# A change to a kernel

A Trainium2 kernel in Tile. Each change is traced through the code before it is run; then its result is given, and at the end why.

## The inputs

From the reference program:

~~~python
D_MODEL = 1024
BATCH = 1
SEQ = 256
DEPTH = 2
DN_HEADS = 8
DN_DK = 64
DN_DV = 64
DN_CHUNK = 64
CONV_W = 4
DN_QKV = DN_HEADS * (2 * DN_DK + DN_DV)
NSA_HEADS = 8
NSA_GROUPS = 2
NSA_HPG = NSA_HEADS // NSA_GROUPS
NSA_DH = 64
CMP_LEN = 32
CMP_STRIDE = 16
SEL_LEN = 64
SEL_TOP = 16
WINDOW = 512
NSA_Q_BLOCK = 64
ROPE_THETA = 10000.0
FFN_DIM = 3584
N_EXPERTS = 8
TOP_K = 2
EPS = 1e-6
NEG = -1e30
FORCE = 1e6
SPLIT_SIZES = (
    DN_QKV,
    DN_HEADS * DN_DV,
    DN_HEADS,
    DN_HEADS,
    NSA_HEADS * NSA_DH,
    NSA_GROUPS * NSA_DH,
    NSA_GROUPS * NSA_DH,
    NSA_GROUPS * NSA_DH,
    NSA_GROUPS * NSA_DH,
    NSA_GROUPS * NSA_DH,
    NSA_GROUPS * NSA_DH,
    3 * NSA_HEADS,
    2 * D_MODEL,
)
P_IN = sum(SPLIT_SIZES)
kernel_name = 'hybrid_deltanet_nsa_moe_adaln_trunk'
~~~

The reference program's inputs, by name, type and shape:

~~~text
x: float32 [1, 256, 1024]
c: float32 [1, 1024]
positions: int32 [1, 256]
w_ada: float32 [2, 1024, 6144]
b_ada: float32 [2, 6144]
norm_mix: float32 [2, 1024]
norm_ffn: float32 [2, 1024]
w_in: float32 [2, 1024, 5416]
conv_w: float32 [2, 4, 1536]
a_log: float32 [2, 8]
dt_bias: float32 [2, 8]
dn_norm: float32 [2, 64]
cmp_pos: float32 [2, 2, 32, 64]
w_cmp1: float32 [2, 2, 2048, 64]
w_cmp2: float32 [2, 2, 64, 64]
q_norm: float32 [2, 64]
k_norm: float32 [2, 3, 64]
w_oa: float32 [2, 512, 1024]
w_ob: float32 [2, 512, 1024]
w_out: float32 [2, 1024, 1024]
w1_dense: float32 [1, 1024, 3584]
w3_dense: float32 [1, 1024, 3584]
w2_dense: float32 [1, 3584, 1024]
w_router: float32 [1, 1024, 8]
w1_moe: float32 [1, 8, 1024, 3584]
w3_moe: float32 [1, 8, 1024, 3584]
w2_moe: float32 [1, 8, 3584, 1024]
~~~

## The kernel

This version passes the check below. Parts that the changes do not touch are left out, as marked.

~~~python
import math
from contextlib import ExitStack
import numpy as np
import concourse.bass as bass
import concourse.tile as tile
from concourse import mybir
F32 = mybir.dt.float32
F32R = mybir.dt.float32r
I32 = mybir.dt.int32
AF = mybir.ActivationFunctionType
OP = mybir.AluOpType
AX = mybir.AxisListType
P = 128
D = 1024
KT = 8
RAWS = 4
SPL = 3
SPLM = 1
RAWM = 2
QTAG = (("pj", "dn", "ns"), ("dn", "ns", "pj"))
NPE = (4, 4, 0, 2)
S = 256
NT = 2
PIN = 5416
FF = 3584
NE = 8
EPS = 1e-6
NEG = -1e30
MAGIC = 1597463007.0
BIGR = 12582912.0
O_Z, O_B, O_MG = 1536, 2048, 3368
NSA_W = O_MG - O_B
C_B, C_A, C_Q, C_CK, C_CV, C_SK, C_SV, C_WK, C_WV, C_NG = 0, 8, 16, 528, 656, 784, 912, 1040, 1168, 1296
# ... lines 34 to 40 left out
    ex = (np.arange(0, 64, 2, dtype=np.float32) / np.float32(64)).astype(np.float32)
# ... lines 42 to 53 left out
    sel = np.zeros((P, P), np.float32)
# ... lines 55 to 68 left out
    off, cur = {}, 0
# ... lines 70 to 73 left out
_, COFF = const_table()
NCONST = sum(n for _, n in COFF.values())
def trunk(ctx, tc, A, out, dbg=None, stop=None):
    nc = tc.nc
    dbg = dbg or (lambda name, ap: None)
    pool = lambda name, bufs=1, **k: ctx.enter_context(tc.tile_pool(name=name, bufs=bufs, **k))
    cst = pool("cst")
    raws = pool("raws")
    spl = pool("spl")
    act = pool("act")
    big = pool("big")
    BIG = ("L0", "L0b", "L1", "qk", "ge", "mg0")
    NSA = ("mt", "UU", "taba", "tabb", "tabca", "tabcb", "kT", "zb", "kd", "pr", "pT")
    cur = {}
    def bank(tag, name="ps"):
        if tag == "mi":
            seq["mi"] = seq.get("mi", -1) + 1
            tag = ("no", "pj", "pj")[seq["mi"] % 3]
        return cur["psum"].tile([P, 512], F32, tag=tag, name=name, bufs=cur["bufs"][tag])
    def psum_pool(name, **bufs):
        assert sum(bufs.values()) == 8
        es_ = ExitStack()
        cur["psum"] = es_.enter_context(tc.tile_pool(name=name, bufs=1, space=bass.MemoryType.PSUM))
        cur["bufs"] = bufs
        return es_
    mm = nc.tensor.matmul
    V, SC, G = nc.vector, nc.scalar, nc.gpsimd
    ct = cst.tile([P, NCONST], F32, name="ct")
    NC0 = 2 * P + 64
    nc.scalar.dma_start(ct[:, 0:NC0], A["consts"][:, 0:NC0])
    C = {k: ct[:, o:o + n] for k, (o, n) in COFF.items()}
    ident = C["ident"]
    ones = C["ones"]
    def tr(out_, in_, k=P):
        return nc.tensor.transpose(out_, in_, ident[:k, :k])
    def bc(ap, shape):
        return ap.to_broadcast(shape)
    def rsq(src, n, scale, name, post):
        ha = cst.tile([P, n], F32, tag=f"rsq_a{n}", name=name + "a", bufs=2)
        y = cst.tile([P, n], F32, tag=f"rsq_y{n}", name=name + "y", bufs=2)
        u = cst.tile([P, n], F32, tag=f"rsq_u{n}", name=name + "u", bufs=2)
# ... lines 115 to 117 left out
        V.tensor_scalar(u.bitcast(I32), ha.bitcast(I32), 1, None, op0=OP.logical_shift_right)
        V.tensor_scalar(y.bitcast(I32), u.bitcast(I32), -1.0, MAGIC - 2.0 ** 22, op0=OP.mult, op1=OP.add)
        V.tensor_tensor(u, y, y, op=OP.mult)
        V.scalar_tensor_tensor(u, u, -1.0, ha, op0=OP.mult, op1=OP.mult)
        V.scalar_tensor_tensor(u, u, 5.0 / 3, u, op0=OP.add, op1=OP.mult)
        V.scalar_tensor_tensor(y, u, 1.25, y, op0=OP.add, op1=OP.mult)
        V.tensor_tensor(u, y, y, op=OP.mult)
        V.scalar_tensor_tensor(u, u, -2.25, ha, op0=OP.mult, op1=OP.mult)
        V.scalar_tensor_tensor(y, u, 1.5, y, op0=OP.add, op1=OP.mult)
# ... lines 127 to 130 left out
    ini = es0.enter_context(tc.tile_pool(name="init", bufs=1))
    r1 = ini.tile([P, P], F32, name="r1")
    r2 = ini.tile([P, P], F32, name="r2")
    r3 = ini.tile([P, P], F32, name="r3")
    rc = ini.tile([8, P], F32, name="rc")
    xtok = ini.tile([P, NT, D], F32, name="xtok")
# ... lines 137 to 143 left out
    posi = cst.tile([P, 3], I32, name="posi")
    vb = cst.tile([P, 2, 272], F32, name="vb")
    V.memset(posi, 0)
    manual = ExitStack()
    manual.enter_context(tc.manual_schedule(engines={mybir.EngineType.PE, mybir.EngineType.DVE, mybir.EngineType.SP}))
    ps1 = psum_pool("psum", dn=3, ns=2, no=1, pj=2)
    cols = cst.tile([P, 3, P], F32, name="cols")
    pt = bank("dn", "pcol")
    cact = cst.tile([P, 8], F32, name="cact")
    tr(pt[:, 0:8], rc, 8)
    SC.activation(cact, pt[:, 0:8], AF.Exp, scale=-1.0)
    V.tensor_scalar(cact, cact, 1.0, None, op0=OP.add)
# ... lines 156 to 163 left out
    xT = cst.tile([P, KT, S], F32, name="xT")
    acc = act.tile([P, NT, D], F32, tag="acc", name="acc")
    wr = cst.tile([P, KT, NE], F32, name="wr")
    def slot_raw(name):
        more = cur.get("raw") or []
        i = seq["load"] = seq.get("load", -1) + 1
        i %= RAWS + len(more)
        if i < RAWS:
            return raws.tile([P, 2048], F32, tag="raw", name=name, bufs=RAWS)
        pl_, tag = more[i - RAWS]
        return pl_.tile([P, 2048], F32, tag=tag, name=name, bufs=1)
    def load(src, k, n, name, per=0):
        per = per or min(k, 2048 // n // 4 * 4)
        rs = []
        for k0 in range(0, k, per):
            r = slot_raw(name)
            m = min(per, k - k0)
            r = r[:, :m * n].rearrange("p (k n) -> p k n", k=m)
            nc.sync.dma_start(r, src[:, k0:k0 + m])
            rs.append(r)
        return lambda k_, n_=None: rs[k_ // per][:, k_ % per] if n_ is None else rs[k_ // per][:, k_ % per:k_ % per + n_]
    seq = {"split": 0}
    def split(src, shape, name):
        i = seq["split"]
        seq["split"] += 1
        extra = cur.get("spl")
        if extra is not None and i % (SPL + SPLM) >= SPL:
            pl_, tag, n = extra, "2", SPLM
        else:
            pl_, tag, n = spl, "", SPL
        hi = pl_.tile([P, 1072], F32R, tag="hi" + tag, name=name + "h", bufs=n)
        lo = pl_.tile([P, 1072], F32R, tag="lo" + tag, name=name + "l", bufs=n)
        n = int(np.prod(shape))
        hi, lo = hi[:, :n], lo[:, :n]
        if len(shape) == 2:
            hi = hi.rearrange("p (a b) -> p a b", a=shape[0])
            lo = lo.rearrange("p (a b) -> p a b", a=shape[0])
        SC.activation(hi, src, AF.Copy)
        eng = cur.get("lo") or (G if extra is not None and i % 4 == 0 else V)
        cur["last"] = eng.tensor_tensor(lo, src, hi.bitcast(F32), op=OP.subtract).ins
        return hi, lo
    def mm3(o, w, x, start, stop):
        mm(o, w[0], x[0], start=start, stop=False, skip_group_check=True)
        mm(o, w[0], x[1], start=False, stop=False, skip_group_check=True)
        mm(o, w[1], x[0], start=False, stop=stop, skip_group_check=True)
    modc = [cst.tile([P, 48], F32, name=f"modc{l}") for l in range(2)]
    pend = []
    def ada(l, o, tag="pj", npe=0, turn=False):
        w = load(A["w_ada"][l][:, o:o + 512].rearrange("(k p) n -> p k n", p=P), KT, 512, f"ada{l}_{o}")
        acc = cur["tmp"].tile([P, 512], F32, tag="adacc", name=f"adacc{l}_{o}", bufs=2)
# ... lines 214 to 223 left out
    def flush():
# ... lines 225 to 231 left out
        if turn:
            red = cst.tile([P, 16], F32, tag="red", name="red", bufs=2)
            for i in range(2):
                tt = cur["tmp"].tile([P, S], F32, tag="ht", name="adat", bufs=3)
# ... lines 236 to 244 left out
    def norm_start(name, tag="dn", gather=False):
        pss = bank(tag, "pss")
        kept = []
        def add(k):
            sq = cur["tmp"].tile([P, S], F32, tag="ht", name=name + "s", bufs=3)
# ... lines 250 to 263 left out
    def norm_scale(sums, name):
        return rsq(sums[:, 0:NT], 2, 1.0 / D, name + "r", None)
    def norm_bc(r, tag="dn"):
        pb = bank(tag, "pb")
        for t in range(NT):
            tr(pb[:, t * P:(t + 1) * P], bc(r[:, t:t + 1], [P, P]))
        return pb
    def norm_mod(l, which, name, pb, part=None):
        sh, sc_ = (0, 8) if which == 0 else (24, 32)
        w = (n_mix if which == 0 else n_ffn)[:, l * 8:l * 8 + 8]
        if not part:
            cur["am"] = cst.tile([P, 8], F32, tag="am", name=name + "am", bufs=2)
            cur["hx"] = (act.tile([P, KT, S], F32R, tag="hh", name=name + "h"),
                         act.tile([P, KT, S], F32R, tag="hl", name=name + "l"))
        am = cur["am"]
        hh, hl = cur["hx"]
# ... lines 280 to 283 left out
        for k in (*ks, None):
            if k is not None:
                s_ = modc[l][:, sh + k:sh + k + 1]
                f = cur["tmp"].tile([P, S], F32, tag="ht", name=name + "f", bufs=3)
# ... lines 288 to 293 left out
        return hh, hl
    def chunk_b(raw, x, c0=0, kk=KT, tag="pj", pb=None, ks=None):
        pb = bank(tag, "pj") if pb is None else pb
        for k4 in ks or range(0, kk, 4):
            hi, lo = split(raw(k4, 4)[:, :, c0:c0 + 256], (4, 256), "w")
            for k in range(4):
                for j in range(2):
                    c = slice(j * P, (j + 1) * P)
                    mm3(pb[:, j * S:(j + 1) * S], (hi[:, k, c], lo[:, k, c]), (x[0][:, k4 + k], x[1][:, k4 + k]),
                        start=(k4 + k == 0 and j == 0), stop=k4 + k == kk - 1)
        return pb
    def chunk_t(pb, raw, x, n, ks):
        for k4 in ks:
            hi, lo = split(raw(k4, 4), (4, n), "wn")
            for k in range(4):
                kt = k4 + k
                for t in range(NT):
                    s = slice(t * P, (t + 1) * P)
                    o = pb[t][:, 0:n]
                    mm(o, x[0][:, kt, s], hi[:, k], start=kt == 0, stop=False)
                    mm(o, x[0][:, kt, s], lo[:, k], start=False, stop=False)
                    mm(o, x[1][:, kt, s], hi[:, k], start=False, stop=kt == KT - 1)
    def win_cols(l, c0, n, k0=0):
        f = load(A["w_in"][l][k0 * P:, c0:c0 + n].rearrange("(k p) n -> p k n", p=P), KT - k0, n, f"win{l}_{c0}")
        return lambda k_, n_=None: f(k_ - k0, n_)
    def win_half(l, c0, n):
        return load(A["w_in"][l][0:D // 2, c0:c0 + n].rearrange("(k p) n -> p k n", p=P), 4, n, f"win{l}_{c0}")
    cs = cst.tile([P, 2, 3, 32], F32, name="cs")
    csf = cs.rearrange("p a t n -> p (a t n)")
    lg = csf[:, 0:24].rearrange("p (t e) -> p t e", e=8)
    before = csf[:, 24:88].rearrange("p (e o) -> p e o", e=8)
    gfr = (ct[:, COFF["los"][0]:COFF["los"][0] + 512], vb.rearrange("p l n -> p (l n)")[:, 0:512])
    def tables():
        posf = cst.tile([P, 3], F32, name="posf")
        G.tensor_copy(posf, posi)
        at = cur["tmp"].tile([P, 288], F32, tag="ang", name="ang")
# ... lines 330 to 333 left out
        G.tensor_scalar(tq, tq, BIGR, None, op0=OP.add)
        G.tensor_scalar(tq, tq, -BIGR, None, op0=OP.add)
        rest = 2 * math.pi
# ... lines 337 to 349 left out
        G.tensor_tensor(ang, ang, tq, op=OP.subtract)
        G.tensor_scalar(cs[:, 0], ang, pi_lo, -pi_lo, op0=OP.min, op1=OP.max)
        SC.activation(cs, cs, AF.Sin)
    def rope_tabs(l, mp):
        ta = mp.tile([P, NT, 3, 64], F32, tag="taba", name=f"taba{l}")
        tb = mp.tile([P, NT, 3, 64], F32, tag="tabb", name=f"tabb{l}")
        tca = mp.tile([P, 64], F32, tag="tabca", name=f"tabca{l}")
        tcb = mp.tile([P, 64], F32, tag="tabcb", name=f"tabcb{l}")
        def mk(a, b, w, t):
            for h in range(2):
                G.tensor_tensor(a[:, h * 32:h * 32 + 32], w[:, h * 32:h * 32 + 32], cs[:, 0, t], op=OP.mult)
                G.tensor_tensor(b[:, h * 32:h * 32 + 32], w[:, 32 - h * 32:64 - h * 32], cs[:, 1, t], op=OP.mult)
            G.tensor_scalar(b[:, 0:32], b[:, 0:32], -1.0, None, op0=OP.mult)
# ... lines 363 to 367 left out
    def mixer(l, hx, mp, late, begun=()):
        rd = lambda c0, n: win_cols(l, c0, n)
        es_ = ExitStack()
        mq = es_.enter_context(tc.tile_pool(name="nsa", bufs=1, side="right"))
        T = lambda shape, name, bufs=1, tag=None: (
            big if (tag or name) in BIG else mq if (tag or name) in NSA else mp).tile(
# ... lines 374 to 379 left out
        npk = T([P, NT, 536], "npk")
        def proj(dst, c0, n):
            o0 = O_B + c0 + {id(npb): 0, id(npc): C_CK, id(npk): C_SK}[id(dst)]
            half = o0 in begun
            pb = begun[o0] if half else [bank("pj", "pn") for _ in range(NT)]
            with tc.issue_after(cur["normed"]) if half else ExitStack():
                chunk_t(pb, win_cols(l, o0, n, 4 if half else 0), hx, n, (4,) if half else (0, 4))
            for t in range(NT):
                if dst is npc:
                    for d in range(2):
                        SC.activation(dst[:, t, :, d], pb[t][:, 0:n].rearrange("p (a d) -> p a d", a=4), AF.Copy)
                else:
                    SC.activation(dst[:, t, c0:c0 + n], pb[t][:, 0:n], AF.Copy)
        K_SV, K_WK, K_WV, K_NG = C_SV - C_SK, C_WK - C_SK, C_WV - C_SK, C_NG - C_SK
        proj(npb, 0, 264)
        sg = T([P, NT, 32], "sg")
        def sigm(d, src):
            SC.activation(d, src, AF.Exp, scale=-1.0)
            V.tensor_scalar(d, d, 1.0, None, op0=OP.add)
            V.reciprocal(d, d)
# ... lines 400 to 407 left out
        V.tensor_scalar(ym, ya, 0.0, None, op0=OP.max)
        V.scalar_tensor_tensor(ye, ya, -1.0, ya, op0=OP.mult, op1=OP.min)
        SC.activation(ye, ye, AF.Exp)
        V.tensor_scalar(ya, ye, 2.0, None, op0=OP.add)
        V.reciprocal(ya, ya)
        V.tensor_tensor(ye, ye, ya, op=OP.mult)
        V.tensor_tensor(ya, ye, ye, op=OP.mult)
# ... lines 415 to 417 left out
        V.scalar_tensor_tensor(gg, gg, 1.0, ye, op0=OP.add, op1=OP.mult)
        V.scalar_tensor_tensor(gg, gg, 2.0, ym, op0=OP.mult, op1=OP.add)
# ... lines 420 to 425 left out
        qk = T([P, 2, 4, S], "qk")
# ... lines 427 to 467 left out
        for a8 in range(2):
            w1s = []
            for kv in range(2):
                w1 = cur["tmp"].tile([P, 512], F32, tag="adacc", name=f"wc1{l}{kv}{a8}", bufs=2)
# ... lines 472 to 557 left out
        for s, src in ((1, kf), (0, qf)):
            for b in range(4):
                sq = cur["tmp"].tile([P, S], F32, tag="ht", name="sq", bufs=3)
# ... lines 561 to 577 left out
        X = bv
        kb = T([P, 4, S], "kb")
        masks = mq.tile([P, 2, P], F32R, tag="masks", name=f"masks{l}")
# ... lines 581 to 591 left out
        L0 = [T([P, 4, 2, S], n_) for n_ in ("L0", "L0b")]
        L1 = T([P, 8, 2, P], "L1")
        UU = T([P, 3, 16, 16], "UU")
# ... lines 595 to 597 left out
        LT = lambda t, hs_: L0[hs_.start // 4][:, :, 0, 0:P] if t == 0 else L1[:, hs_, 0]
# ... lines 599 to 664 left out
        py = bank("dn", "py")
# ... lines 666 to 671 left out
        V.tensor_tensor(T32, T32, v16(p2), op=OP.subtract)
# ... lines 673 to 678 left out
        py = bank("dn", "py")
# ... lines 680 to 690 left out
        W = T([P, 8, 64], "W", tag="cx")
# ... lines 692 to 712 left out
        of = T([P, 4, S], "of", tag="kb")
# ... lines 714 to 724 left out
        for b in range(4):
            sq = cur["tmp"].tile([P, S], F32, tag="ht", name="sq", bufs=3)
# ... lines 727 to 731 left out
        V.tensor_tensor(rr, rq, rq, op=OP.mult)
        V.tensor_tensor(rr, rr, pq[:, 0:16].rearrange("p (t h) -> p t h", t=NT), op=OP.mult)
        ro = rsq(rr.rearrange("p t h -> p (t h)"), 16, 1.0 / 64, f"ro{l}", 0.5).rearrange("p (t h) -> p t h", t=NT)
        V.tensor_tensor(rr, rq, ro, op=OP.mult)
# ... lines 736 to 827 left out
        bh = mp.tile([P, 4, S], F32R, tag="qT", name=f"obh{l}")
        bl = mp.tile([P, 4, S], F32R, tag="npk", name=f"obl{l}")
        SC.activation(bh, ob, AF.Copy)
        V.tensor_tensor(bl, ob, bh.bitcast(F32), op=OP.subtract)
        es_.close()
        if l:
            early.append(es1.enter_context(tc.tile_pool(name="early", bufs=1, side="right")))
        def gates(half):
            m_ = T([P, KT, S], f"mg{half}", tag="ge" if half else None)
            for c in range(2):
                raw = rd(O_MG + half * D + c * 512, 512)
                for b in range(0, 4, 2):
                    SC.activation(m_[:, c * 4 + b:c * 4 + b + 2], v2(chunk_b(raw, hx, b * P)), AF.Tanh, scale=0.5)
                late(half * 3 + c)
            return m_
# ... lines 843 to 858 left out
        raw = rd(O_Z, 512)
        xhl = big.tile([P, 2, 4, S], F32R, tag="qk", name=f"oa{l}")
# ... lines 861 to 873 left out
        yh = act.tile([P, KT, S], F32R, tag="hh", name=f"yh{l}")
        yl = act.tile([P, KT, S], F32R, tag="hl", name=f"yl{l}")
# ... lines 876 to 880 left out
        if l:
# ... lines 882 to 888 left out
            am = cst.tile([P, 8], F32, tag="am", name="am", bufs=2)
# ... lines 890 to 915 left out
        def part(k):
            mm(pl[0:8, 0:S], wam[:, k], xT[:, k], start=k == 0, stop=k == KT - 1, skip_group_check=True)
        with tc.manual_schedule(engines={mybir.EngineType.PE}):
# ... lines 919 to 938 left out
    def dense(hx, mp):
        py = [bank(t, "py") for t in ("dn", "dn", "dn", "no")]
        v2 = lambda ps_: ps_.rearrange("p (j s) -> p j s", j=2)
        more = [(0, 5120), (0, 5632)] + [(1, 512 * i) for i in range(12)]
        def up(c):
            cw = slice(c * 256, (c + 1) * 256)
            r1_ = load(A["w1_dense"][0][:, cw].rearrange("(k p) n -> p k n", p=P), KT, 256, f"w1_{c}")
            r3_ = load(A["w3_dense"][0][:, cw].rearrange("(k p) n -> p k n", p=P), KT, 256, f"w3_{c}")
            return [chunk_b(r_, hx) for r_ in (r1_, r3_)]
        def mid(pb):
            u = mp.tile([P, 2, S], F32, tag="mt", name="u", bufs=2)
            uh = mp.tile([P, 2, S], F32R, tag="pr", name="uh", bufs=2)
            ul = mp.tile([P, 2, S], F32R, tag="pT", name="ul", bufs=2)
            SC.activation(u, v2(pb[0]), AF.Silu)
            V.tensor_tensor(u, u, v2(pb[1]), op=OP.mult)
            SC.activation(uh, u, AF.Copy)
            V.tensor_tensor(ul, u, uh.bitcast(F32), op=OP.subtract)
            return uh, ul
        def down(c, uh, ul):
            r2_ = load(A["w2_dense"][0][c * 256:c * 256 + 256].rearrange("(j p) n -> p j n", p=P), 2, D, f"w2_{c}", 2)
            for j in range(2):
                hi, lo = split(r2_(j), (D,), "w2")
                for k in range(KT):
                    kc = slice(k * P, k * P + P)
                    mm3(py[k // 2][:, (k % 2) * S:(k % 2) * S + S], (hi[:, kc], lo[:, kc]), (uh[:, j], ul[:, j]),
                        start=(c == 0 and j == 0 and k % 2 == 0), stop=(c == 13 and j == 1))
# ... lines 965 to 980 left out
    def moe(mp, lg, rf, px, am, manual):
        T = lambda shape, name, dt=F32, bufs=1, tag=None: mp.tile(shape, dt, tag=tag or name, name=name, bufs=bufs)
        v4 = lambda ps_: ps_.rearrange("p (n i) -> p n i", n=4)
        W1, W3, W2 = (A[n][0] for n in ("w1_moe", "w3_moe", "w2_moe"))
        rank = T([P, NT, 8], "rank")
        sel = T([P, NT, 8], "sel")
        cmp_ = T([P, NT, 8, 8], "cmp", bufs=2, tag="u")
        eq = T([P, NT, 8, 8], "eq", bufs=2, tag="u")
        own, other = bc(lg[:, :, :, None], [P, NT, 8, 8]), bc(lg[:, :, None, :], [P, NT, 8, 8])
        V.tensor_tensor(eq, own, other, op=OP.is_equal)
        V.tensor_tensor(cmp_, own, other, op=OP.is_lt)
        V.tensor_tensor(eq, eq, bc(before[:, None], [P, NT, 8, 8]), op=OP.mult)
        V.tensor_tensor(cmp_, cmp_, eq, op=OP.add)
        V.tensor_reduce(rank, cmp_, axis=AX.X, op=OP.add)
        V.tensor_scalar(sel, rank, 2.0, None, op0=OP.is_lt)
        def one_hot(slot_e, small=False):
            oneh = T([P, NT, P], "oneh")
            for t in range(NT):
                if small:
                    V.tensor_scalar(oneh[:, t].rearrange("p (a i) -> p a i", a=2), bc(C["iota1"][:, None, 0:64], [P, 2, 64]),
                                    slot_e[:, t:t + 1], None, op0=OP.is_equal)
                else:
                    V.tensor_scalar(oneh[:, t], C["iota1"], slot_e[:, t:t + 1], None, op0=OP.is_equal)
            return oneh
        xr = act.tile([P, NT, D], F32, tag="hh", name="xr")
        for q, t, pt_ in px:
            cur["xr"] = SC.activation(xr[:, t, q * 512:q * 512 + 512], pt_, AF.Copy, scale=rf[:, t:t + 1]).ins
        for q, t, pt_ in px:
            SC.activation(acc[:, t, q * 512:q * 512 + 512], pt_, AF.Copy)
        mi = lambda name: bank("pj", name)
        def hidden():
            seq["ph"] = seq.get("ph", -1) + 1
            return bank(("dn", "dn", "dn", "no")[seq["ph"] % 4], "ph")
        pk = mi("pk")
        mm(pk[:, 0:8], C["upi"], sel[:, 0], start=True, stop=True)
        mm(pk[:, 8:16], ones, sel[:, 0], start=True, stop=False)
        mm(pk[:, 8:16], C["upi"], sel[:, 1], start=False, stop=True)
        slot = T([P, NT, 8], "slot")
        V.tensor_tensor(slot, sel, pk[:, 0:16].rearrange("p (t e) -> p t e", t=NT), op=OP.mult)
        oneh = one_hot(slot[:, :, 0])
        def gather(oneh):
            gh = T([P, KT, P], "gh", F32R)
            gl = T([P, KT, P], "gl", F32R)
            for q in range(2):
                pg = mi("pg")
                for j in range(4):
                    k = q * 4 + j
                    for t in range(NT):
                        mm(pg[:, j * P:(j + 1) * P], xr[:, t, k * P:(k + 1) * P], oneh[:, t], start=t == 0, stop=t == NT - 1)
                f = T([P, 4, P], "gf", F32, 2, tag="u")
                ks = slice(q * 4, q * 4 + 4)
                for j in range(4):
                    k = q * 4 + j
                    V.tensor_scalar(f[:, j], pg[:, j * P:(j + 1) * P], am[:, k:k + 1], modc[1][:, 24 + k:25 + k],
                                    op0=OP.mult, op1=OP.add)
                SC.activation(gh[:, ks], f, AF.Copy)
                V.tensor_tensor(gl[:, ks], f, gh[:, ks].bitcast(F32), op=OP.subtract)
            return gh, gl
        def gather_small(oneh):
            g = T([P, KT, 64], "gs", tag="gh")
            pg = mi("pg")
            for k in range(KT):
                for t in range(NT):
                    mm(pg[:, k * 64:(k + 1) * 64], xr[:, t, k * P:(k + 1) * P], oneh[:, t, 0:64], start=t == 0, stop=t == NT - 1)
            for k in range(KT):
                V.tensor_scalar(g[:, k], pg[:, k * 64:(k + 1) * 64], am[:, k:k + 1], modc[1][:, 24 + k:25 + k],
                                op0=OP.mult, op1=OP.add)
            return g
        def turned(oneh, dt=F32R):
            onet = T([P, S], "onet", dt, 2)
            pt_ = mi("pot")
            for t in range(NT):
                tr(pt_[:, t * P:(t + 1) * P], oneh[:, t])
            SC.activation(onet, pt_[:, 0:S], AF.Copy)
            return onet
        def held(k):
            return tc.issue_after(cur["squared"] if k < 3 else cur["xr"]) if k > 1 else ExitStack()
        GRP = ((0, 1024), (1024, 1024), (2048, 1024), (3072, 512))
        def blocks(w, e, r0, n, c0, width, get):
            per = 2048 // width
            for i in range(0, n, per):
                r = get().rearrange("p (k n) -> p k n", k=per)
                a = r0 + i * P
                nc.sync.dma_start(r, w[bass.ds(e, 1), a:a + per * P, c0:c0 + width].rearrange("e (k p) n -> p (e k) n", p=P))
                for j in range(per):
                    yield r[:, j]
        class Large:
            def __init__(self, e, g, get, first=False):
                self.e, self.g, self.get, self.first, self.u, self.py = e, g, get, first, {}, None
            def up(self, q):
                c0, width = GRP[q]
                gh, gl = self.g
                self.ph = []
                for w in (W1, W3):
                    early = self.first and q == 0 and w is W1
                    pa = [hidden() for _ in range(width // 512)]
                    for k, raw in enumerate(blocks(w, self.e, 0, KT, c0, width, self.get)):
                        cur["lo"] = G if early and k in (2, 3) else V
                        with held(k) if early else ExitStack():
                            hi, lo = split(raw, (width,), "wm")
                        for s_, d_ in ((gh, hi), (gl, hi), (gh, lo)):
                            for i, p_ in enumerate(pa):
                                mm(p_, s_[:, k], d_[:, i * 512:i * 512 + 512], start=k == 0 and d_ is hi and s_ is gh,
                                   stop=k == KT - 1 and d_ is lo)
                    self.ph.append(pa)
            def mid(self, q):
                if q == 0:
                    self.uu = T([P, 2, 8, P], "uu", F32R)
                uh, ul = self.u[q] = self.uu[:, 0], self.uu[:, 1]
                for i, (p1, p3) in enumerate(zip(*self.ph)):
                    u = T([P, 512], "u", F32, 2)
                    SC.activation(u, p1, AF.Silu)
                    V.tensor_tensor(u, u, p3, op=OP.mult)
                    pt_ = mi("put")
                    for j in range(4):
                        tr(pt_[:, j * P:(j + 1) * P], u[:, j * P:(j + 1) * P])
                    b = slice(4 * i, 4 * i + 4)
                    SC.activation(uh[:, b], v4(pt_), AF.Copy)
                    V.tensor_tensor(ul[:, b], v4(pt_), uh[:, b].bitcast(F32), op=OP.subtract)
            def down(self, q):
                c0, width = GRP[q]
                if q == 0:
                    self.py = [bank("ns", "py") for _ in range(2)]
                uh, ul = self.u[q]
                nb = width // P
                for j, raw in enumerate(blocks(W2, self.e, c0, nb, 0, D, self.get)):
                    cur["lo"] = V
                    hi, lo = split(raw, (D,), "w2")
                    for s_, d_ in ((uh, hi), (ul, hi), (uh, lo)):
                        for n, p_ in enumerate(self.py):
                            mm(p_, s_[:, j], d_[:, n * 512:n * 512 + 512], start=q + j == 0 and d_ is hi and s_ is uh,
                               stop=q == 3 and j == nb - 1 and d_ is lo)
            def scatter(self, n, onet, fin):
                y = T([P, 512], "u", F32, 2)
                V.tensor_tensor(y, self.py[n], gfr[n], op=OP.mult)
                yh, yl = T([P, 512], "yh", F32R), T([P, 512], "yl", F32R)
                SC.activation(yh, y, AF.Copy)
                V.tensor_tensor(yl, y, yh.bitcast(F32), op=OP.subtract)
                po = [mi("pso") for t in range(NT)]
                for i, y_ in enumerate((yh, yl)):
                    for t in range(NT):
                        mm(po[t], onet[:, t * P:(t + 1) * P], y_, start=i == 0, stop=i == 1)
                for t in range(NT):
                    fin(t, n, po[t])
        class Small:
            def __init__(self, e, g, get):
                self.e, self.g, self.get, self.u, self.py = e, g, get, {}, None
            def up(self, q):
                c0, width = GRP[q]
                h = width // 2
                self.ph = []
                for w in (W1, W3):
                    p_ = hidden()
                    for k, raw in enumerate(blocks(w, self.e, 0, KT, c0, width, self.get)):
                        for i in range(2):
                            mm(p_[i * 64:i * 64 + 64, 0:h], self.g[:, k], raw[:, i * h:i * h + h], start=k == 0, stop=k == KT - 1,
                               skip_group_check=True)
                    self.ph.append(p_)
            def mid(self, q):
                h = GRP[q][1] // 2
                nb = h // P
                u = T([P, 512], "u", F32, 2)
                p1, p3 = self.ph
                SC.activation(u[:, 0:h], p1[:, 0:h], AF.Silu)
                V.tensor_tensor(u[:, 0:h], u[:, 0:h], p3[:, 0:h], op=OP.mult)
                pt_ = mi("put")
                for j in range(nb):
                    tr(pt_[:, j * P:(j + 1) * P], u[:, j * P:(j + 1) * P])
                if q == 0:
                    self.uu = T([P, 2, 4, P], "us", tag="uu")
                ut = self.u[q] = self.uu[:, q % 2]
                SC.activation(ut[:, 0:nb], pt_[:, 0:h].rearrange("p (n i) -> p n i", n=nb), AF.Copy)
            def down(self, q):
                c0, width = GRP[q]
                if q == 0:
                    self.py = bank("ns", "py")
                nb = width // P
                for j, raw in enumerate(blocks(W2, self.e, c0, nb, 0, D, self.get)):
                    i, b = divmod(j, nb // 2)
                    for n in range(2):
                        mm(self.py[n * 64:n * 64 + 64], self.u[q][:, b, i * 64:i * 64 + 64], raw[:, n * 512:n * 512 + 512],
                           start=q + j == 0, stop=q == 3 and j == nb - 1, skip_group_check=True)
            def scatter(self, t, onet, fin):
                if t == 0:
                    self.y = T([P, 512], "yh")
                    V.tensor_tensor(self.y, self.py, gf2, op=OP.mult)
                po = [mi("pso") for n in range(2)]
                for n in range(2):
                    r = slice(n * 64, n * 64 + 64)
                    mm(po[n], onet[r, t * P:(t + 1) * P], self.y[r], start=True, stop=True)
                for n in range(2):
                    fin(t, n, po[n])
        gf2 = T([P, 512], "gf2")
        seq["m"] = 0
        cur["spl"] = mp
        ring = ([(big, t, 1) for t in BIG] + [(raws, "raw", RAWS)] * RAWS + [(act, "hl", 1)] + [(early[0], "rawm", RAWM)] * RAWM
                + [(None, xT.rearrange("p k s -> p (k s)"), 1)])
        def tiles():
            i = seq["m"]
            seq["m"] += 1
            if i == 3:
                return T([P, 2048], "m3", tag="uu")
            pl_, tag, n = ring[(i - (i > 3)) % len(ring)]
            return tag if pl_ is None else pl_.tile([P, 2048], F32, tag=tag, name=f"m{i}", bufs=n)
        def add_to(w, done=None):
            def fin(t, n, po):
                d = slice(n * 512, n * 512 + 512)
                V.scalar_tensor_tensor(acc[:, t, d], po, w(t), acc[:, t, d], op0=OP.mult, op1=OP.add)
                if done:
                    done(t, d)
            return fin
        o_ = out.rearrange("o (t p) d -> p (o t) d", p=P)
        def store(t, d):
            (nc.sync if t else nc.scalar).dma_start(o_[:, t, d], acc[:, t, d])
        PLACE = (4, 0, 1, 5, 2, 3, 6)
        SMALL = 4
        cnti = T([P, 1], "cnti", I32)
        ordi = T([P, 7], "ordi", I32)
        comb = T([P, NT, 8], "comb")
        late_ = T([P, NT, 8], "late")
        sp = T([P, NT, 7], "sp")
        cp = T([P, NT, 7], "cp")
        g = gather(oneh)
        manual.close()
        def rest():
            pk = mi("pk")
            mm(pk[:, 0:8], ones, sel[:, 0], start=True, stop=False)
            mm(pk[:, 0:8], ones, sel[:, 1], start=False, stop=True)
            cnt = T([P, 8], "cnt")
            V.tensor_copy(cnt, pk[:, 0:8])
            r8 = T([P, 8], "r8")
            more, same_ = T([P, 8, 8], "more"), T([P, 8, 8], "same")
            own_, other_ = bc(cnt[:, :, None], [P, 8, 8]), bc(cnt[:, None, :], [P, 8, 8])
            V.tensor_tensor(more, own_, other_, op=OP.is_lt)
            V.tensor_tensor(same_, own_, other_, op=OP.is_equal)
            V.tensor_tensor(same_, same_, before, op=OP.mult)
            V.tensor_tensor(more, more, same_, op=OP.add)
            V.tensor_reduce(r8, more[:, :, 1:8], axis=AX.X, op=OP.add)
            perm = T([P, 7, 7], "perm")
            pe_ = T([P, 7, 7], "pe", tag="same")
            for i, place in enumerate(PLACE):
                V.tensor_scalar(perm[:, i], r8[:, 1:8], float(place), None, op0=OP.is_equal)
            of_ = T([P, 7], "of")
            V.tensor_tensor(pe_, perm, bc(C["iota8"][:, None, 1:8], [P, 7, 7]), op=OP.mult)
            V.tensor_reduce(of_, pe_, axis=AX.X, op=OP.add)
            V.tensor_copy(ordi, of_)
            def sorted_(dst, src):
                for t in range(NT):
                    V.tensor_tensor(pe_, perm, bc(src[:, t, None, 1:8], [P, 7, 7]), op=OP.mult)
                    V.tensor_reduce(dst[:, t], pe_, axis=AX.X, op=OP.add)
            sorted_(sp, slot)
            few = T([P, 8], "few")
            V.tensor_scalar(few, r8, float(SMALL), 64.0, op0=OP.is_ge, op1=OP.mult)
            V.memset(few[:, 0:1], 0.0)
            for t in range(NT):
                V.scalar_tensor_tensor(late_[:, t], slot[:, t], -128.0, few, op0=OP.add, op1=OP.add)
            V.tensor_tensor(cnt, cnt, few, op=OP.add)
            mx_ = T([P, 1], "mx")
            V.tensor_reduce(mx_, cnt, axis=AX.X, op=OP.max)
            V.tensor_copy(cnti, mx_)
            oh = [T([P, NT, 8], f"oh{i}") for i in range(2)]
            m = [T([P, NT], f"m{i}") for i in range(2)]
            wt = T([P, 2, NT], "wt")
            for i in range(2):
                V.tensor_scalar(oh[i], rank, float(i), None, op0=OP.is_equal)
                V.tensor_tensor(comb, lg, oh[i], op=OP.mult)
                V.tensor_reduce(m[i], comb, axis=AX.X, op=OP.add)
            V.tensor_tensor(wt[:, 1], m[1], m[0], op=OP.subtract)
            SC.activation(wt[:, 1], wt[:, 1], AF.Exp)
            V.tensor_scalar(wt[:, 0], wt[:, 1], 1.0, None, op0=OP.add)
            V.reciprocal(wt[:, 0], wt[:, 0])
            V.tensor_tensor(wt[:, 1], wt[:, 1], wt[:, 0], op=OP.mult)
            for i in range(2):
                V.tensor_tensor(oh[i], oh[i], bc(wt[:, i][:, :, None], [P, NT, 8]), op=OP.mult)
            V.tensor_tensor(comb, oh[0], oh[1], op=OP.add)
            dbg("comb", comb)
            sorted_(cp, comb)
            for n in range(2):
                r = slice(n * 64, n * 64 + 64)
                SC.activation(gf2[r], gfr[n][r], AF.Copy)
        kinds = [False] + [place >= SMALL for place in PLACE]
        weight = lambda i: (lambda t: cp[:, t, i - 1:i] if i else comb[:, t, 0:1])
        prev = None
        for i, small in enumerate(kinds):
            if i == 0:
                ex = Large(0, g, tiles, first=True)
            else:
                e = nc.values_load(ordi[0:1, i - 1:i], engines=[mybir.EngineType.SP], min_val=1, max_val=7,
                                   skip_runtime_bounds_check_because="it is the number of one of the experts 1 to 7")
                ex = (Small if small else Large)(e, g, tiles)
            for q in range(4):
                ex.up(q)
                if i + q == 0:
                    onet = turned(oneh)
                    rest()
                if q == 0:
                    ex.mid(0)
                if q < 2 and prev:
                    prev.scatter(q, lonet, add_to(weight(i - 1)))
                if q == 0:
                    continue
                if q == 3 and i < NE - 1:
                    oneh = one_hot(sp[:, :, i], kinds[i + 1])
                ex.down(q - 1)
                ex.mid(q)
                if q == 3 and i < NE - 1:
                    g = (gather_small if kinds[i + 1] else gather)(oneh)
                    lonet, onet = onet, turned(oneh, F32 if kinds[i + 1] else F32R)
            ex.down(3)
            prev = ex
        for n in range(2):
            prev.scatter(n, onet, add_to(weight(NE - 1), store))
        mx = nc.values_load(cnti[0:1, 0:1], min_val=0, max_val=S + 64)
        with tc.If(mx > P):
            with tc.For_i(0, NE, 1) as ev:
                es_ = T([P, NT], "es")
                ec = T([P, NT], "ec")
                V.tensor_copy(es_, late_[:, :, bass.ds(ev, 1)].rearrange("p t o -> p (t o)"))
                V.tensor_copy(ec, comb[:, :, bass.ds(ev, 1)].rearrange("p t o -> p (t o)"))
                oneh = one_hot(es_)
                g = gather(oneh)
                onet = turned(oneh)
                ex = Large(ev, g, lambda: raws.tile([P, 2048], F32, tag="raw", name="ro", bufs=RAWS))
                for q in range(4):
                    ex.up(q)
                    ex.mid(q)
                    ex.down(q)
                for n in range(2):
                    ex.scatter(n, onet, add_to(lambda t: ec[:, t:t + 1]))
            for n in range(2):
                for t in range(NT):
                    store(t, slice(n * 512, n * 512 + 512))
    cur["tmp"] = ini
    cur["raw"] = [(ini, f"more{i}") for i in range(4)]
    def small(part):
        dma = nc.sync.dma_start
        if part == 0:
            ps_ = A["positions"]
            dma(posi[:, 0:2], ps_.rearrange("o (t p) -> p (o t)", p=P))
            dma(posi[0:30, 2:3], bass.AP(tensor=ps_.tensor, offset=ps_.offset + 31, ap=[[0, 2], [16, 15], [1, 1]]))
            dma(r2[0:96], A["conv_w"].rearrange("l w (a p) -> (l w a) p", p=P))
            dn = A["dn_norm"]
            dma(r2[96:98].rearrange("l (h d) -> l h d", h=2),
                bass.AP(tensor=dn.tensor, offset=dn.offset, ap=[[64, 2], [0, 2], [1, 64]]))
        else:
            dma(r3[0:64], A["cmp_pos"].rearrange("l k (a b) d -> (l k a) (b d)", b=2))
# ... lines 1327 to 1331 left out
    def columns(j, r, tag="dn"):
        pt = bank(tag, "pcol")
        tr(pt[:, 0:P], r)
        SC.activation(cols[:, j], pt[:, 0:P], AF.Copy)
# ... lines 1336 to 1342 left out
    ss = cst.tile([P, NT], F32, name="ss")
    for t in range(NT):
        SC.activation(cur["tmp"].tile([P, D], F32, tag="sqx", name="sqx"), xtok[:, t], AF.Square, accum_out=ss[:, t:t + 1])
# ... lines 1346 to 1351 left out
    pbs = ini.tile([P, S], F32, name="pbs")
# ... lines 1353 to 1379 left out
    early = []
    with tc.tile_pool(name="mix", bufs=1) as mp:
        cur["tmp"] = mp
        for l in range(2):
            if l:
                hx = norm_mod(l, 0, f"hm{l}", norm_bc(norm_scale(add.sums, f"hm{l}")))
            def late(i):
                if l == 0:
                    for j in ((0, 1), (2,), (), (3,), (4, 5), ())[i]:
                        ada(0, 2048 + 512 * j)
# ... lines 1390 to 1396 left out
            if l == 0:
                hx = norm_mod(l, 1, f"hf{l}", norm_bc(norm_scale(add.sums, f"hf{l}")))
                cur["raw"] = [(big, t) for t in BIG]
                with tc.tile_pool(name="dense", bufs=1) as mq:
# ... lines 1401 to 1404 left out
        manual.enter_context(tc.manual_schedule(engines={mybir.EngineType.PE, mybir.EngineType.DVE}))
# ... lines 1406 to 1409 left out
    with tc.tile_pool(name="moe", bufs=1) as mp:
# ... lines 1411 to 1414 left out
_INS = ["x", "c", "positions", "w_ada", "b_ada", "norm_mix", "norm_ffn", "w_in", "conv_w", "a_log", "dt_bias", "dn_norm",
        "cmp_pos", "w_cmp1", "w_cmp2", "q_norm", "k_norm", "w_oa", "w_ob", "w_out", "w1_dense", "w3_dense", "w2_dense",
        "w_router", "w1_moe", "w3_moe", "w2_moe"]
def kernel(**inputs):
# ... lines 1419 to 1422 left out
    for name in _INS + ["consts"]:
        a = const_table()[0] if name == "consts" else np.ascontiguousarray(inputs[name])
        arrays[f"in_{name}_dram"] = a
        args[name] = nc.dram_tensor(f"in_{name}_dram", a.shape, mybir.dt.from_np(a.dtype), kind="ExternalInput").ap()
    out = nc.dram_tensor("out_0_dram", (1, S, D), F32, kind="ExternalOutput").ap()
# ... lines 1428 to 1432 left out
~~~

## The check

Each version is built for the chip and then run in the instruction-level simulator with its race detector on. The run must end, and the outputs must be finite and agree with the reference within bounds. A version can fail by a data race, a semaphore race, a deadlock, NaN or inf, wrong values, a read of memory that it has not written, or a refusal by the build. The simulator fills memory that was never written with NaN and refuses most reads of bytes that still belong to an earlier tile. Tile gives a tile its slot at its first write; tiles of one tag take their slots in the order in which the code first writes them, while other ready work may be reordered; a deadlock over slots is found when the kernel is built. The race detector takes semaphore waits and drains, with what follows from them, as order. Queue order serves between TensorE's matmuls and transposes, except in the row-tile case below; on another engine it does not order a compute instruction's write after an earlier compute instruction's read, whatever the distance. It also counts as data races, when nothing orders them, two engines on one PSUM bank and 32-partition quadrant, reads included; two matmuls from different row tiles of one tiling mode into one bank and quadrant; and two Pool instructions in which different Q7 cores both read or both write the same 16 partitions, the cores being counted from each operand's start partition. A wait on an engine's compute instruction covers its earlier compute instructions. Most reads of SBUF or PSUM bytes last written under another tensor's name are refused, padding included.

## Change 1, to the kernel above

~~~diff
--- before.py
+++ after.py
@@ -1015,9 +1015,12 @@
         mm(pk[:, 0:8], C["upi"], sel[:, 0], start=True, stop=True)
         mm(pk[:, 8:16], ones, sel[:, 0], start=True, stop=False)
         mm(pk[:, 8:16], C["upi"], sel[:, 1], start=False, stop=True)
+        mm(pk[:, 16:24], ones, sel[:, 0], start=True, stop=False)
+        mm(pk[:, 16:24], ones, sel[:, 1], start=False, stop=True)
+        cnt0 = T([P, 1], "cnt0", I32)
+        V.tensor_copy(cnt0, pk[:, 16:17])
         slot = T([P, NT, 8], "slot")
         V.tensor_tensor(slot, sel, pk[:, 0:16].rearrange("p (t e) -> p t e", t=NT), op=OP.mult)
-        oneh = one_hot(slot[:, :, 0])
         def gather(oneh):
             gh = T([P, KT, P], "gh", F32R)
             gl = T([P, KT, P], "gl", F32R)
@@ -1053,31 +1056,29 @@
                 tr(pt_[:, t * P:(t + 1) * P], oneh[:, t])
             SC.activation(onet, pt_[:, 0:S], AF.Copy)
             return onet
-        def held(k):
-            return tc.issue_after(cur["squared"] if k < 3 else cur["xr"]) if k > 1 else ExitStack()
         GRP = ((0, 1024), (1024, 1024), (2048, 1024), (3072, 512))
         def blocks(w, e, r0, n, c0, width, get):
             per = 2048 // width
             for i in range(0, n, per):
-                r = get().rearrange("p (k n) -> p k n", k=per)
-                a = r0 + i * P
-                nc.sync.dma_start(r, w[bass.ds(e, 1), a:a + per * P, c0:c0 + width].rearrange("e (k p) n -> p (e k) n", p=P))
+                r = loaded.pop(0) if loaded else fetch(w, e, r0 + i * P, per, c0, width, get)
                 for j in range(per):
                     yield r[:, j]
+        def fetch(w, e, a, per, c0, width, get):
+            r = get().rearrange("p (k n) -> p k n", k=per)
+            nc.sync.dma_start(r, w[bass.ds(e, 1), a:a + per * P, c0:c0 + width].rearrange("e (k p) n -> p (e k) n", p=P))
+            return r
         class Large:
-            def __init__(self, e, g, get, first=False):
-                self.e, self.g, self.get, self.first, self.u, self.py = e, g, get, first, {}, None
+            def __init__(self, e, g, get):
+                self.e, self.g, self.get, self.u, self.py = e, g, get, {}, None
             def up(self, q):
                 c0, width = GRP[q]
                 gh, gl = self.g
                 self.ph = []
                 for w in (W1, W3):
-                    early = self.first and q == 0 and w is W1
                     pa = [hidden() for _ in range(width // 512)]
                     for k, raw in enumerate(blocks(w, self.e, 0, KT, c0, width, self.get)):
-                        cur["lo"] = G if early and k in (2, 3) else V
-                        with held(k) if early else ExitStack():
-                            hi, lo = split(raw, (width,), "wm")
+                        cur["lo"] = V
+                        hi, lo = split(raw, (width,), "wm")
                         for s_, d_ in ((gh, hi), (gl, hi), (gh, lo)):
                             for i, p_ in enumerate(pa):
                                 mm(p_, s_[:, k], d_[:, i * 512:i * 512 + 512], start=k == 0 and d_ is hi and s_ is gh,
@@ -1192,7 +1193,6 @@
         o_ = out.rearrange("o (t p) d -> p (o t) d", p=P)
         def store(t, d):
             (nc.sync if t else nc.scalar).dma_start(o_[:, t, d], acc[:, t, d])
-        PLACE = (4, 0, 1, 5, 2, 3, 6)
         SMALL = 4
         cnti = T([P, 1], "cnti", I32)
         ordi = T([P, 7], "ordi", I32)
@@ -1200,14 +1200,17 @@
         late_ = T([P, NT, 8], "late")
         sp = T([P, NT, 7], "sp")
         cp = T([P, NT, 7], "cp")
-        g = gather(oneh)
+        cnt = T([P, 8], "cnt")
+        V.tensor_copy(cnt, pk[:, 16:24])
         manual.close()
-        def rest():
-            pk = mi("pk")
-            mm(pk[:, 0:8], ones, sel[:, 0], start=True, stop=False)
-            mm(pk[:, 0:8], ones, sel[:, 1], start=False, stop=True)
-            cnt = T([P, 8], "cnt")
-            V.tensor_copy(cnt, pk[:, 0:8])
+        loaded = []
+        for q in range(2):
+            c0, width = GRP[q]
+            for w in (W1, W3):
+                for i in range(0, KT, 2):
+                    if len(loaded) < len(ring) + 1:
+                        loaded.append(fetch(w, 0, i * P, 2, c0, width, tiles))
+        def rest(PLACE):
             r8 = T([P, 8], "r8")
             more, same_ = T([P, 8, 8], "more"), T([P, 8, 8], "same")
             own_, other_ = bc(cnt[:, :, None], [P, 8, 8]), bc(cnt[:, None, :], [P, 8, 8])
@@ -1258,38 +1261,49 @@
             for n in range(2):
                 r = slice(n * 64, n * 64 + 64)
                 SC.activation(gf2[r], gfr[n][r], AF.Copy)
-        kinds = [False] + [place >= SMALL for place in PLACE]
         weight = lambda i: (lambda t: cp[:, t, i - 1:i] if i else comb[:, t, 0:1])
-        prev = None
-        for i, small in enumerate(kinds):
-            if i == 0:
-                ex = Large(0, g, tiles, first=True)
-            else:
-                e = nc.values_load(ordi[0:1, i - 1:i], engines=[mybir.EngineType.SP], min_val=1, max_val=7,
-                                   skip_runtime_bounds_check_because="it is the number of one of the experts 1 to 7")
-                ex = (Small if small else Large)(e, g, tiles)
-            for q in range(4):
-                ex.up(q)
-                if i + q == 0:
-                    onet = turned(oneh)
-                    rest()
-                if q == 0:
-                    ex.mid(0)
-                if q < 2 and prev:
-                    prev.scatter(q, lonet, add_to(weight(i - 1)))
-                if q == 0:
-                    continue
-                if q == 3 and i < NE - 1:
-                    oneh = one_hot(sp[:, :, i], kinds[i + 1])
-                ex.down(q - 1)
-                ex.mid(q)
-                if q == 3 and i < NE - 1:
-                    g = (gather_small if kinds[i + 1] else gather)(oneh)
-                    lonet, onet = onet, turned(oneh, F32 if kinds[i + 1] else F32R)
-            ex.down(3)
-            prev = ex
-        for n in range(2):
-            prev.scatter(n, onet, add_to(weight(NE - 1), store))
+        def experts(first, PLACE):
+            kinds = [first] + [place >= SMALL for place in PLACE]
+            oneh = one_hot(slot[:, :, 0], first)
+            g = (gather_small if first else gather)(oneh)
+            prev = None
+            for i, small in enumerate(kinds):
+                if i == 0:
+                    ex = (Small if small else Large)(0, g, tiles)
+                else:
+                    e = nc.values_load(ordi[0:1, i - 1:i], engines=[mybir.EngineType.SP], min_val=1, max_val=7,
+                                       skip_runtime_bounds_check_because="it is the number of one of the experts 1 to 7")
+                    ex = (Small if small else Large)(e, g, tiles)
+                for q in range(4):
+                    ex.up(q)
+                    if i + q == 0:
+                        onet = turned(oneh, F32 if first else F32R)
+                        rest(PLACE)
+                    if q == 0:
+                        ex.mid(0)
+                    if q < 2 and prev:
+                        prev.scatter(q, lonet, add_to(weight(i - 1)))
+                    if q == 0:
+                        continue
+                    if q == 3 and i < NE - 1:
+                        oneh = one_hot(sp[:, :, i], kinds[i + 1])
+                    ex.down(q - 1)
+                    ex.mid(q)
+                    if q == 3 and i < NE - 1:
+                        g = (gather_small if kinds[i + 1] else gather)(oneh)
+                        lonet, onet = onet, turned(oneh, F32 if kinds[i + 1] else F32R)
+                ex.down(3)
+                prev = ex
+            for n in range(2):
+                prev.scatter(n, onet, add_to(weight(NE - 1), store))
+        was, had = dict(seq), list(loaded)
+        few0 = nc.values_load(cnt0[0:1, 0:1], min_val=0, max_val=S)
+        with tc.If(few0 > 64) as branch:
+            experts(False, (4, 0, 1, 5, 2, 3, 6))
+        with branch.Else():
+            seq.update(was)
+            loaded[:] = had
+            experts(True, (0, 4, 1, 5, 2, 3, 6))
         mx = nc.values_load(cnti[0:1, 0:1], min_val=0, max_val=S + 64)
         with tc.If(mx > P):
             with tc.For_i(0, NE, 1) as ev:
~~~

### Trace

1. The hunks in order.
- H1: two matmuls into `pk[:, 16:24]` (a `pj` bank), new I32 tile `cnt0`; `oneh` moves away.
- H2: `held` removed; `blocks` pops from `loaded` or calls the new `fetch`; `Large` loses `first`, `lo` always on V.
- H3: `PLACE` becomes an argument.
- H4: `g = gather(oneh)` removed; `cnt` copied from `pk`; a prefetch loop calls `tiles()` up to `len(ring) + 1` times before the experts; `rest` loses its own `pk`.
- H5: the expert loop becomes `experts(first, PLACE)`, traced in `tc.If(few0 > 64)` and in `Else`; `seq` and `loaded` are restored in between.

2. H1, accumulation. Three groups share the bank `pk`: columns 0:8, 8:16, 16:24, issued one after another. Does the third `start=True` spoil the first two? The Trainium skill, "PSUM — Partial Sum Buffer", states that a first matmul clears the written-bits of the bank and leaves the data. Both earlier groups have ended with `stop=True` and receive no further matmul, so `slot` reads intact values. The readers (`cnt0`, `slot`, `cnt`) are all VectorE with one PSUM input each, and Tile orders them after TensorE on that bank. `cnt0` is SBUF, 4-byte, written before `values_load`.

3. Ring length. `BIG` gives 6 entries, `raw` 4, `hl` 1, `rawm` 2, `xT` 1: 14. The cap is 15. The prefetch offers 2 (q) × 2 (w) × 4 = 16 fetches, so 15 are issued, with `i` = 0 to 14:
- i=0,1,2: `L0`, `L0b`, `L1`; i=3: `m3` with tag `uu` in `mp`, bufs 1.
- i=4,5,6: ring 3,4,5 = `qk`, `ge`, `mg0`; i=7 to 10: the four `raw` slots.
- i=11: `hl`; i=12,13: `rawm`; i=14: `xT`.
Each slot is filled once, so the prefetch does not wait on itself. After it every ring slot and the only `uu` slot hold a tile that was written outside the branch and is read only inside.

4. Does the pop order match the fetch order? Fetches 0–3 are W1 group 0, 4–7 W3 group 0, 8–11 W1 group 1, 12–14 W3 group 1 rows 0 to 767. In `experts`, q=0 runs `ex.up(0)` (8 pops), `ex.mid(0)`, `continue`. q=1 runs `ex.up(1)` before `ex.down(0)`: 7 pops, then `fetch` with `r0 + i * P` = 768 for the last W3 block. `per` = 2048 // 1024 = 2 agrees with the prefetch. The weights line up for both `Large` and `Small`.

5. Lifetime of the prefetched tiles. `had = list(loaded)` and `loaded[:] = had` hand the same 15 tiles to both arms. Tile `m3` is therefore read by `up(0)` in the If arm (`split(raw, ...)` at k=6,7) and by `up(0)` in the Else arm (`mm(..., raw[:, i * h:i * h + h], ...)`). A tile's release depends on all its accessors, and the last of them stand in the Else arm, traced after the whole If arm.

6. Who asks for those slots inside the If arm? `Large.mid(0)` runs `self.uu = T([P, 2, 8, P], "uu", F32R)`: tag `uu`, bufs 1, the slot of `m3`. Its first write is `SC.activation(uh[:, b], v4(pt_), AF.Copy)`, where it must receive the slot. In the passing code `m3` had all its readers in `up(0)`, ahead of `mid(0)`, so the release came first. Now the release of `m3` waits for readers in the Else arm. An `If` block is scheduled as a discrete unit whose instructions do not interleave with those outside it. The chain: the write of `uu` in the If arm needs the release of `m3`; the release needs the Else arm's matmuls; the Else arm comes after the If arm, which cannot finish without `uu`. No printed line gives `uu` a second slot or gives each arm its own copy.

7. The same chain on the ring. With `seq["m"]` = 15, the sixteenth call takes `ring[(15 - 1) % 14]` = `ring[0]`: a new tile of tag `L0`, bufs 1, first written by `nc.sync.dma_start` in `fetch`. The slot is held by `m0`, whose readers include the Else arm's `up(0)`. i=16 (`L0b`), i=17 (`L1`) and onward repeat this; `raw` has 4 of 4 slots held and `rawm` 2 of 2. Only `xT`, which is reused by name and takes no slot, escapes. The passing kernel's own `tc.If` allocates `raw` tiles inside a block, but there the earlier holders have no reader left; the case differs. Two outcomes remain at build time: a reported slot deadlock, or a builder check on tiles that live across both arms. The printed lines show a cycle over slots.

8. Tiles first written inside an arm but created outside: `ordi`, `comb`, `late_`, `sp`, `cp`, `cnti`, `gf2`. Both arms call `rest(PLACE)`, which writes each of them, so the reads after the branch (`cnti`, `late_`, `comb`) find data on either path. `cnt` is written before the branch and updated once by `V.tensor_tensor(cnt, cnt, few, op=OP.add)` in whichever arm runs.

9. Removed waits. `held` supplied only `tc.issue_after` edges for scheduling; data dependencies stay with Tile. Removing G from `lo` takes two Pool instructions away and adds none.

10. Values in the Else arm. It runs when expert 0 has at most 64 tokens, the capacity of `Small`. `kinds` = [True, False, True, False, True, False, False, True] for `(0, 4, 1, 5, 2, 3, 6)`. `one_hot(slot[:, :, 0], True)`, `gather_small` and `turned(oneh, F32)` match how later small experts are served. `gf2` is written in `rest` at i+q=0, before expert 0's `scatter` at i=1. `few[:, 0:1]` = 0 keeps expert 0's late threshold at 128, which 64 tokens cannot reach. `prev.scatter(q, lonet, ...)` needs `lonet`, set at q=3 of the trip before. `hidden()` banks in `Small.up`: one per weight, fewer than `Large`. No numerical fault appears here.

11. Space. `cnt0` is new and small; `cnt` existed. Tags are shared between the arms, so the pools grow by a few bytes; no sum is needed.

12. Weighing. Steps 2, 4, 8, 9 and 10 close. Steps 6 and 7 expose a slot cycle that follows from the allocation lines alone and does not depend on the schedule or on the input: single-slot tags `uu` and `L0` are requested in the If arm while their holders still have readers in the Else arm. It is met during the build, ahead of any race or stale read that the simulator might report. A refusal worded as a builder check on the branch ranks second, and a per-arm release that lets the kernel pass ranks behind both. The forecast is a deadlock found at build time.

Verdict before the run: it deadlocks (chance of passing: 20 in 100).

### Result

The version deadlocked.

~~~text
DeadlockException: Deadlock detected!
Tile m15_10421 (needed by I-10422, InstDMACopy from kernel.py::1068) is waiting for a slot of tag 'L0' of pool 'big' (bufs=1); all of that tag's slots are held by m0_9947.
Tile m16_10445 (needed by I-10446, InstDMACopy from kernel.py::1068) is waiting for a slot of tag 'L0b' of pool 'big' (bufs=1); all of that tag's slots are held by m1_9949.
Tile m17_10467 (needed by I-10468, InstDMACopy from kernel.py::1068) is waiting for a slot of tag 'L1' of pool 'big' (bufs=1); all of that tag's slots are held by m2_9951.
Tile m18_10489 (needed by I-10490, InstDMACopy from kernel.py::1068) is waiting for a slot of tag 'qk' of pool 'big' (bufs=1); all of that tag's slots are held by m4_9955.
Tile m19_10511 (needed by I-10512, InstDMACopy from kernel.py::1068) is waiting for a slot of tag 'ge' of pool 'big' (bufs=1); all of that tag's slots are held by m5_9957.
Tile m20_10555 (needed by I-10556, InstDMACopy from kernel.py::1068) is waiting for a slot of tag 'mg0' of pool 'big' (bufs=1); all of that tag's slots are held by m6_9959.
Tile m21_10577 (needed by I-10578, InstDMACopy from kernel.py::1068) is waiting for a slot of tag 'raw' of pool 'raws' (bufs=4); all of that tag's slots are held by m10_9967, m7_9961, m8_9963, m9_9965.
Tile m25_10667 (needed by I-10668, InstDMACopy from kernel.py::1068) is waiting for a slot of tag 'hl' of pool 'act' (bufs=1); all of that tag's slots are held by m11_9969.
Tile m26_10689 (needed by I-10690, InstDMACopy from kernel.py::1068) is waiting for a slot of tag 'rawm' of pool 'early' (bufs=2); all of that tag's slots are held by m12_9971, m13_9973.
Tile uu_10256 (needed by I-10265, InstActivation from kernel.py::1099) is waiting for a slot of tag 'uu' (without tag= or offset=, a tile's tag is its name) of pool 'moe' (bufs=1); all of that tag's slots are held by m3_9953.
[cut]
~~~

## Trying a fix

Steps 6 and 7 found this fault. The ten printed waits are theirs: `uu` against `m3`, and `m15` to `m26` against `m0` to `m13`, whose slots must outlive the If arm for the Else arm's readers; the list is cut. A repair must stop requesting those slots inside an arm.

~~~diff
--- before.py
+++ after.py
@@ -1177,11 +1177,12 @@
         ring = ([(big, t, 1) for t in BIG] + [(raws, "raw", RAWS)] * RAWS + [(act, "hl", 1)] + [(early[0], "rawm", RAWM)] * RAWM
                 + [(None, xT.rearrange("p k s -> p (k s)"), 1)])
+        turns = []
         def tiles():
             i = seq["m"]
             seq["m"] += 1
-            if i == 3:
-                return T([P, 2048], "m3", tag="uu")
-            pl_, tag, n = ring[(i - (i > 3)) % len(ring)]
-            return tag if pl_ is None else pl_.tile([P, 2048], F32, tag=tag, name=f"m{i}", bufs=n)
+            if i < len(ring):
+                pl_, tag, n = ring[i]
+                turns.append(tag if pl_ is None else pl_.tile([P, 2048], F32, tag=tag, name=f"m{i}", bufs=n))
+            return turns[i % len(ring)]
         def add_to(w, done=None):
             def fin(t, n, po):
@@ -1209,5 +1210,5 @@
             for w in (W1, W3):
                 for i in range(0, KT, 2):
-                    if len(loaded) < len(ring) + 1:
+                    if len(loaded) < len(ring):
                         loaded.append(fetch(w, 0, i * P, 2, c0, width, tiles))
         def rest(PLACE):
~~~

The 14 ring tiles are created once, before the branch, and later fetches rewrite them as `xT` already is, so no arm requests their slots; accesses order each rewrite. `uu` no longer holds a prefetched block: 14 of 16 fetches stay early, and pops 12 and 13 still match W3 group 1. Space does not grow. The risk is a second fault behind the deadlock, chiefly how waits on the prefetch and on tiles such as `acc` carry into the Else arm. Chance of passing: 66 in 100.

The patched version passed the check.

The pass confirms the cure: with ring tiles built once and `uu` free of a prefetch, the build orders both arms; the patched version was not run on a chip. The cause's "must stop requesting those slots inside an arm" is too strong: `uu` is still requested there, and by the same rule fetching in each arm should also break the cycle, though that was not tried. One prefetch of 15 is given up. Neither hunk was tested alone.

## Why change 1 failed

The rule comes from the code and the message: a tile keeps its slot at least until its last access is done, and a new tile of that tag waits for a free slot. Readers in the Else arm are traced after the whole If arm and count too. Before the change the `tiles()` lines were safe, because each tile's readers were all traced before its slot was requested again. On a refill of the same tile only the order of accesses counts.

On a chip. The build stops while the instructions are being ordered, so no program exists and nothing reaches a chip.

The trace in hindsight. The forecast was right. Steps 6 and 7 decided it: the message names the `uu` slot and the ring tags in the traced order. No `xT` line appears in the printed part, as step 7 expected.

Step 7 rested on an inference about how a tile read in both arms is released. The result bears it out: no per-arm release, and a slot deadlock rather than another builder refusal. Step 6's cycle, on `uu`, is absent from the patched version. Steps 8 and 10 could not be tested by the version that deadlocked. The pass of the patched version agrees with them for the path that its input took, which no printed line names.

To carry over. When tiles filled before a `tc.If` are used inside it, list every tag whose slots they hold and check whether either arm allocates a new tile of that tag; with no spare slot, the build deadlocks.
